# A change to a kernel

A Trainium2 kernel in raw Bass. Each change is traced through the code before it is run; then its result is given, and at the end why.

## The inputs

From the reference program:

~~~python
D_MODEL = 1024
BATCH = 1
SEQ = 512
DEPTH = 1
HG_HEADS = 4
HG_HEAD_K = 128
HG_HEAD_V = 128
HG_KEY = HG_HEADS * HG_HEAD_K
HG_VAL = HG_HEADS * HG_HEAD_V
GLA_HEADS = 4
GLA_HEAD_K = 64
GLA_HEAD_V = 128
GLA_KEY = GLA_HEADS * GLA_HEAD_K
GLA_VAL = GLA_HEADS * GLA_HEAD_V
GLA_GATE_RANK = 16
GLA_GATE_NORMALIZER = 16.0
MIX_WIDTH = HG_VAL + GLA_VAL
IN_SPLITS = (HG_KEY, HG_KEY, HG_VAL, HG_VAL, GLA_KEY, GLA_KEY, GLA_VAL, GLA_GATE_RANK, GLA_VAL)
IN_WIDTH = sum(IN_SPLITS)
CHUNK = 64
PEER_HEADS = 8
PEER_N_KEYS = 128
PEER_N_EXPERTS = PEER_N_KEYS * PEER_N_KEYS
PEER_QUERY_DIM = 256
PEER_HALF = PEER_QUERY_DIM // 2
PEER_TOPK = 16
PEER_BLOCK = 128
EPS = 1e-6
D_MIX = D_MODEL
HEAD_DIM = 64
RET_WIDTH = D_MIX // 2
SB_WIDTH = D_MIX - RET_WIDTH
N_RET_HEADS = RET_WIDTH // HEAD_DIM
N_SB_HEADS = SB_WIDTH // HEAD_DIM
RET_CHUNK = 128
SB_BLOCK = 128
ROPE_BASE = 10000.0
IN_COLS = 4 * RET_WIDTH + 3 * SB_WIDTH
N_KEYS = 128
N_EXPERTS = N_KEYS * N_KEYS
def setup_inputs(seed=0):
    out = dict(first_inputs(seed))
    for name, value in second_inputs(seed + 1).items():
        if name != "x":
            out[name + "_2"] = value
    return out
def setup_inputs(seed=0):
    import zlib
    import numpy as np
    out = dict(_drawn_inputs(seed))
    spreads = {}
    factors = {'hg_lower_logits': 3.486,
     'hg_norm_g': 2.736,
     'sb_q_gain_2': 2.977,
     'sb_k_gain_2': 3.081,
     'gla_norm_g': 3.164,
     'norm2_g': 2.691}
    for name, (base, spread) in spreads.items():
        noise = np.random.default_rng([zlib.crc32(name.encode()), seed]).standard_normal(out[name].shape)
        drawn = base * np.exp(spread * noise) if base else spread * noise
        out[name] = __import__('jax').numpy.asarray(drawn.astype(out[name].dtype))
    for name, factor in factors.items():
        out[name] = (out[name] * factor).astype(out[name].dtype)
    return out
~~~

## The kernel

This version passes the check below. Parts that the changes do not touch are left out, as marked.

~~~python
from contextlib import ExitStack
import numpy as np
import concourse.bass as bass
from concourse import mybir
F32 = mybir.dt.float32
BF16 = mybir.dt.bfloat16
U32 = mybir.dt.uint32
I32 = mybir.dt.int32
ALU = mybir.AluOpType
ACT = mybir.ActivationFunctionType
AX_X = mybir.AxisListType.X
P = 128
D = 1024
KC = D // P
SEQ = 512
NT = SEQ // P
# ... lines 17 to 93 left out
def unit_table():
    short = [FIRST_UNITS + (e + 1) * SHORT_UNITS // (EARLY - AHEAD) for e in range(EARLY - AHEAD)]
    done, table = 0.0, []
    for e in range(EARLY - AHEAD, NKEY - 2):
        blocks = 1 + (e + AHEAD < NKEY)
        pe = 3.45 * blocks + 0.37 * (batches_due(e) - batches_due(e - 1))
        other = 0.53 + 1.69 * (spreads_due(e) - spreads_due(e - 1)) + 1.25 * (pieces_due(e) - pieces_due(e - 1))
        done += max(0.0, min(pe - other, pe - 1.28 * blocks))
# ... lines 102 to 110 left out
CHUNKS = 7 * NT
# ... lines 112 to 115 left out
def bank_of(n):
    return 0 if ALONE <= n < CHUNKS else n % 2
def uses(b, n):
    return sum(bank_of(m) == b for m in range(n))
def chunks_of_head(h):
    return [c for c in (ALONE + 1 + 2 * h, ALONE + 2 + 2 * h) if c < CHUNKS]
# ... lines 122 to 132 left out
    def next(self, sem, by=1):
        self.n[sem.name] = self.n.get(sem.name, 0) + by
        self.eng.wait_ge(sem, self.n[sem.name])
def build(nc, a, out, mod_dram, x_dram, two_pi):
    with ExitStack() as ctx:
# ... lines 138 to 141 left out
        psum = ctx.enter_context(nc.psum_tensor("psum", [P, 8 * 512], F32))[:, :]
        ps = [psum[:, n * 512:(n + 1) * 512] for n in range(8)]
        x = sb("x", NT * D).rearrange("p (t d) -> p t d", t=NT)
        hn = sb("hn", NT * D).rearrange("p (t d) -> p t d", t=NT)
# ... lines 146 to 155 left out
        srow = sb("srow", 1024)
# ... lines 157 to 165 left out
        v1 = part(big, 36, 16).rearrange("p (m t n) -> p m t n", m=2, t=NT)
        sg1 = modm[:, 0:4096].rearrange("p (m t n) -> p m t n", m=2, t=NT)
# ... lines 168 to 172 left out
        glow = srow[0:16, 512:1024]
# ... lines 174 to 180 left out
        hn_, x_ = [v.rearrange("p t d -> p (t d)") for v in (hn, x)]
# ... lines 182 to 201 left out
        vb = [rows[:, 0, :], rows[:, 1, :], srow, part(tmp, 0, 4)]
# ... lines 203 to 243 left out
        z_bank = [ps[1], ps[4], ps[5]]
        stay = [part(big, 8 * n, 8).rearrange("p (j n) -> p j n", j=NT) for n in range(2)]
        wide_sq = part(tmp, 10, 2)
        near = [x_[:, b * 2048:(b + 1) * 2048].rearrange("p (j n) -> p j n", j=NT) for b in range(2)]
# ... lines 248 to 276 left out
        mod_row = srow[0:1, 512:1024]
# ... lines 278 to 293 left out
        pj_free = [sem(f"projection_read{b}") for b in range(2)]
        tr_done = sem("transposed")
        tr_free = [sem(f"transposed_read{b}") for b in range(2)]
        src_ready = sem("to_transpose")
# ... lines 298 to 312 left out
        pv_used = sem("values_read")
# ... lines 314 to 358 left out
        def tr_bank(n):
            return ps[(6 if 24 <= n < 28 else 2) + n % 2]
# ... lines 361 to 370 left out
        def _(sp):
# ... lines 372 to 388 left out
            def set_x_aside(layer):
                sp.wait_ge(src_ready, 12 if layer == 0 else 40)
# ... lines 391 to 414 left out
            with nc.allow_non_contiguous_dma(reason="a few hundred values, one to a partition"):
# ... lines 416 to 418 left out
            with nc.allow_non_contiguous_dma(reason="a few hundred values, one to a partition"):
# ... lines 420 to 428 left out
            sp.dma_start(srow[:, 0:128], a["hg_norm_g"].partition_broadcast(P)).then_inc(cst_in, 16)
            sp.dma_start(srow[:, 128:256], a["gla_norm_g"].partition_broadcast(P)).then_inc(cst_in, 16)
# ... lines 431 to 441 left out
            sp.wait_ge(src_ready, NT)
# ... lines 443 to 461 left out
            sp.wait_ge(pv_used, 8)
# ... lines 463 to 486 left out
            sp.dma_start(srow[:, 0:512], a["ret_norm_gain_2"].partition_broadcast(P)).then_inc(row_in, 16)
            sp.dma_start(srow[:, 512:576], a["sb_q_gain_2"].partition_broadcast(P)).then_inc(row_in, 16)
            sp.dma_start(srow[:, 576:640], a["sb_k_gain_2"].partition_broadcast(P)).then_inc(row_in, 16)
            sp.dma_start(srow[:, 640:704], a["sb_out_gain_2"].partition_broadcast(P)).then_inc(row_in, 16)
            sp.dma_start(lev_[:, 0:3 * P], a["c_sticks"]).then_inc(row_in, 16)
            sp.wait_ge(src_ready, 16)
# ... lines 493 to 503 left out
            sp.wait_ge(pv_used, 8 + 16)
# ... lines 505 to 520 left out
        def _(pe):
            seen = Seen(pe)
            n_out, n_tr, n_sec = [0], [0], [0]
            def next_bank():
# ... lines 525 to 527 left out
                if uses(b, n):
                    pe.wait_ge(pj_free[b], uses(b, n))
                return ps[b]
# ... lines 531 to 560 left out
            def transpose_tile(t):
                seen.next(src_ready)
                for b in range(2):
                    transpose4([hn[:, t, (4 * b + c) * P:(4 * b + c + 1) * P] for c in range(4)])
# ... lines 565 to 568 left out
            def mixed_to_queries():
                base = n_tr[0] // 2
                w = [section() for s in range(2)]
                def turn_tile(t):
                    seen.next(src_ready)
                    for b in range(2):
                        transpose4([hn[:, t, (4 * b + c) * P:(4 * b + c + 1) * P] for c in range(4)])
# ... lines 576 to 592 left out
            def queries(layer):
                pe.wait_ge(keys_in, 16 * (2 + layer))
                def scores_of(m, behind):
                    n = n_out[0] - 1 - behind
                    pe.wait_ge(pj_free[bank_of(n)], uses(bank_of(n), n + 1))
                    if m >= 4:
                        pe.wait_ge(sc_used, 32 * layer + m - 3)
                    for t in range(2):
                        last = nc.tensor.matmul(ps[4 + m % 4][:, t * P:(t + 1) * P], qst[m % 2][:, t * P:(t + 1) * P],
                                                keysT[:, m % 16, :], start=True, stop=True)
                    last.then_inc(sc_done, 1)
                for half, tokens in enumerate((slice(2 * P, 4 * P), slice(0, 2 * P))):
                    for s in range(4):
                        w = section()
                        for c in range(4):
                            m = 16 * half + 4 * s + c
# ... lines 609 to 616 left out
            def first_product(layer, e):
# ... lines 618 to 621 left out
                for k in range(KC):
                    last = nc.tensor.matmul(ps[4 + e % 2][:, 0:ND], ub[e % UV][:, k, :], hT[:, k, ND:SEQ],
# ... lines 624 to 634 left out
            def turn_picks(layer, n):
                pe.wait_ge(picks_ready, len(DENSE) * layer + n + 1)
                for r, v in enumerate((ia[n], ib[n], gate[:, DENSE[n] * SLOTS:(DENSE[n] + 1) * SLOTS])):
                    last = nc.tensor.transpose(ps[6 + n][:, r * P:(r + 1) * P], v, ident)
                last.then_inc(picks_turned, 1)
            def gates_of_batch(layer, q, n):
# ... lines 641 to 653 left out
                for j in range(BATCH):
                    t = n % 4 * BATCH + j
                    for r in range(3):
                        last = nc.tensor.matmul(ps[6 + n // 4 % 2][:, t * QA:(t + 1) * QA], hit[:, j, :],
# ... lines 658 to 666 left out
                    first_product(layer, e)
            def dense_experts(layer):
                for n in range(BATCHES):
                    gates_of_batch(layer, 0, n)
                    for e in range(blocks_before(n), blocks_before(n + 1)):
                        first_product(layer, e)
                for e in range(NKEY):
                    if EARLY <= e + AHEAD < NKEY:
                        first_product(layer, e + AHEAD)
                    second_product(layer, e)
                    for n in range(batches_due(e - 1), batches_due(e)):
                        gates_of_batch(layer, 1 + n // BATCHES, n % BATCHES)
            pe.wait_ge(ident_in, 16)
            transpose_tokens()
            first_w = [None]
            def chunk(i):
                if i % NT == 0:
                    first_w[0] = section()
                w, bank, c = first_w[0], next_bank(), slice(i % NT * P, (i % NT + 1) * P)
                for k in range(KC):
                    lhs, rhs = (w[:, k, c], hT[:, k, :]) if i // NT in (0, 1, 3) else (hT[:, k, c], w[:, k, :])
                    last = nc.tensor.matmul(bank, lhs, rhs, start=k == 0, stop=k == KC - 1)
                last.then_inc(pj_done, 1)
            def ada_row(n):
                pe.wait_ge(ada_used, 4 * (n + 1))
                if n:
                    pe.wait_ge(ada_copied, n)
                nc.tensor.matmul(ps[7][0:1, :], ones[:, 0:1], ada_sum[n % ADA_SUMS], start=True, stop=True).then_inc(ada_done, 1)
            for i in range(ALONE + 1):
                chunk(i)
                if i == 1:
                    pe.wait_ge(cst_in, 16 * 11)
                    for k in range(KC):
                        last = nc.tensor.matmul(ps[4][0:16, :], w_low[:, k, :], hT[:, k, :], start=k == 0, stop=k == KC - 1)
                    last.then_inc(low_done, 1)
                if i == 2:
                    seen.next(low_copied)
                    for c in range(2):
                        last = nc.tensor.matmul(ps[5 + c], w_up[:, c * P:(c + 1) * P], glow, start=True, stop=True)
                    last.then_inc(low_done, 1)
                for n in ROWS_AFTER.get(i, ()):
                    ada_row(n)
            def mix1(g, h, prt):
                if h >= 1:
                    pe.wait_ge(far_copied, h)
                q256, q128 = qk[0][prt], qk[1][prt]
                nc.tensor.matmul(ps[2][:, 0:256], q256[:, 0:P], q256[:, 256:512], start=True, stop=True)
                nc.tensor.matmul(ps[2][:, 256:512], q256[:, P:2 * P], q256[:, 256:512], start=True, stop=True)
                nc.tensor.matmul(ps[3][:, 0:P], q128[:, 0:P], q128[:, P:2 * P], start=True, stop=True)
                nc.tensor.matmul(ps[3][:, P:2 * P], q128[:, 2 * P:3 * P], q128[:, 3 * P:4 * P], start=True, stop=True)\
                    .then_inc(far_done, 1)
                for t in range(NT):
                    n = h * NT + t
                    if n >= 2:
                        pe.wait_ge(st_ready, n - 1)
                    tt = slice(t * P, (t + 1) * P)
                    for l in range(NLEV):
                        lhs, rhs = (qk[2 + l], qk[2 + l]) if l < NLEV - 1 else (kT[:, g, :], qT[:, g, :])
                        last = nc.tensor.matmul(ps[4 + 2 * (n % 2) + l // 4][:, (l % 4) * P:(l % 4 + 1) * P],
                                                lhs[prt][:, tt], rhs[prt][:, tt], start=True, stop=True)
                    last.then_inc(lev_done, 1)
            def values(h, st, v_of, width, first=False, bank=ps[0]):
                if not first:
                    seen.next(pv_used)
                for t in range(NT):
                    for j in range(t + 1):
# ... lines 733 to 743 stand in the diff
            pe.wait_ge(ada_copied, 12)
            for h, (g, prt) in enumerate(of_group):
# ... lines 746 to 757 stand in the diff
            dense_experts(0)
            def project_tile(w, t):
                bank = next_bank()
                for k in range(KC):
                    last = nc.tensor.matmul(bank, hT[:, k, t * P:(t + 1) * P], w[:, k, :], start=k == 0, stop=k == KC - 1)
                last.then_inc(pj_done, 1)
            def tiles_to_mixer():
                pe.wait_ge(ga_copied, QUARTERS * WIDES)
                w = section()
                for t in GATHERED:
                    transpose_tile(t)
                    transposes_read()
                    if t == 0:
                        pe.wait_ge(x_ready, 3)
                    project_tile(w, t)
                pe.wait_ge(x_ready, NT)
                turn_one()
                for t in DENSE:
                    transpose_tile(t)
                transposes_read()
                for t in DENSE:
                    project_tile(w, t)
                    turn_one()
                turn_one()
            def project_and_turn():
                w = section()
                for t in range(NT):
                    project_tile(w, t)
                    if t:
                        turn_one()
                turn_one()
            n_turn = [0]
            def turn_one():
                r = rt[n_turn[0] % 2]
                n_turn[0] += 1
                seen.next(src_ready)
                transpose4([r[:, c * P:(c + 1) * P] for c in range(4)])
            tiles_to_mixer()
            project_and_turn()
            project_tokens()
            project_tokens()
            project_and_turn()
            project_and_turn()
            project_tokens()
            transposes_read()
            for b in range(2):
                pe.wait_ge(pj_free[b], uses(b, n_out[0]))
            for h in range(8):
                prt = heads[h % 2]
                for j in range(NT):
                    n = h * NT + j
                    if n >= 4:
                        pe.wait_ge(wt_ready, n - 3)
                    nc.tensor.matmul(ps[4 + n % 4][:, 0:SEQ - j * P], rkT[prt, h // 2, j * P:(j + 1) * P],
                                     rqT[prt, h // 2, j * P:SEQ], start=True, stop=True).then_inc(z_done, 1)
                if h >= 1:
                    pe.wait_ge(wt_ready, h * NT)
                    values(h - 1, st1[(h - 1) % 2], lambda j: rv[:, j, (h - 1) * 64:h * 64], 64, first=h == 1)
            pe.wait_ge(wt_ready, 8 * NT)
            values(7, st1[1], lambda j: rv[:, j, 448:512], 64)
            def score(h, j, bank, start, stop):
                prt = heads[h % 2]
                return nc.tensor.matmul(bank[:, 0:SEQ - j * P], skT[prt, h // 2, j * P:(j + 1) * P],
                                        sqT[prt, h // 2, j * P:SEQ], start=start, stop=stop)
            def stick_values(h):
                pe.wait_ge(wt_ready, STICKS + NT * (h + 1))
                values(8 + h, st1[h % 2], lambda i: sv[:, i, h * 64:(h + 1) * 64], 64, False)
            for n in range(STICKS + LOOK):
# ... lines 826 to 831 left out
                if m >= 0:
# ... lines 833 to 835 left out
                    bank = ps[6 + m % 2]
# ... lines 837 to 844 left out
            seen.next(pv_used)
# ... lines 846 to 850 left out
        def _(act):
            seen, step, steps = Seen(act), Chain(act, c_act), Chain(act, c_spread)
            n_out, n_tr = [0], [0]
            def projected():
# ... lines 855 to 857 left out
                return ps[bank_of(n)], pj_free[bank_of(n)]
# ... lines 859 to 874 left out
            def squares(t):
                nc.scalar.activation(hn[:, t, :], x[:, t, :], ACT.Square, accum_out=ss[:, t:t + 1]).then_inc(ss_done, 1)
            def head_out(h, width, at, done, square=None, summed=0, of=ps[0]):
                act.wait_ge(pv_done, done)
                bank = of[:, 0:NT * width].rearrange("p (t n) -> p t n", t=NT)
                last = nc.scalar.activation(hn[:, :, at + h * width:at + (h + 1) * width], bank, ACT.Copy)
                if square is not None:
                    if summed:
                        act.wait_ge(heads_summed, summed)
                    last = nc.scalar.activation(square.rearrange("p (t n) -> p t n", t=NT), bank, ACT.Square)
                last.then_inc(pv_used, 1)
# ... lines 886 to 896 left out
            def take(i):
                bank, free = projected()
                s, c = divmod(i, NT)
                if s == 0:
                    last = nc.scalar.activation(qT[:, c, :], bank, ACT.Silu)
                elif s == 1:
                    last = nc.scalar.activation(kT[:, c, :], bank, ACT.Sigmoid)
                elif s == 2:
                    last = nc.scalar.activation(v1[:, 0, c, :], bank, ACT.Copy)
                elif s == 3:
                    dst = qT[:, 4 + c, :] if c < 2 else kT[:, 2 + c, :]
                    last = nc.scalar.activation(dst, bank, ACT.Copy, scale=64 ** -0.5 if c < 2 else 1.0)
                elif s == 4:
                    last = nc.scalar.activation(v1[:, 1, c, :], bank, ACT.Copy)
                elif s == 5:
                    last = nc.scalar.activation(sg1[:, 0, c, :], bank, ACT.Copy)
                else:
                    last = nc.scalar.activation(sg1[:, 1, c, :], bank, ACT.Silu)
                last.then_inc(free, 1)
            def modulation(n):
                act.wait_ge(ada_done, n + 1)
                if n:
                    act.wait_ge(ada_stored, 16 * n)
                else:
                    act.wait_ge(low_done, 2)
                nc.scalar.activation(mod_row, ps[7][0:1, :], ACT.Copy).then_inc(ada_copied, 1)
            def low_rank_gates():
                for c in range(2):
                    seen.next(dve_to_act)
                    step(nc.scalar.activation(qk[4 + c], cum[:, 4 + c, :], ACT.Abs))
                    step(nc.scalar.activation(qk[4 + c], qk[4 + c], ACT.Exp, scale=-1.0))
                    nc.scalar.activation(qk[4 + c], qk[4 + c], ACT.Ln, bias=1.0).then_inc(act_to_dve, 1)
            def log_forgets():
                for c in range(4):
                    seen.next(dve_to_act)
                    nc.scalar.activation(qk[c], cum[:, c, :], ACT.Ln).then_inc(act_to_dve, 1)
            n_ex = [0]
            def exponentials(g, count):
                for _ in range(count):
                    seen.next(ex_sub)
                    nc.scalar.activation(ex[n_ex[0] % 3], ex[n_ex[0] % 3], ACT.Exp, scale=1.0 if g < 4 else 1 / 16.0).then_inc(ex_done, 1)
                    n_ex[0] += 1
            for i in range(ALONE + 1):
                take(i)
                if i == 1:
                    seen.next(low_done)
                    nc.scalar.activation(glow, ps[4][0:16, :], ACT.Copy).then_inc(low_copied, 1)
                if i == 3:
                    nc.scalar.preload_act_table_set("natural_log_exp_and_others")
                    low_rank_gates()
                for n in ROWS_AFTER.get(i, ()):
                    modulation(n)
                if i == 8:
                    nc.scalar.preload_act_table_set("natural_log_exp_and_others")
                    log_forgets()
                if i == 10:
                    exponentials(0, 4)
                if i == 11:
                    exponentials(0, NQK - 4)
            act.wait_ge(ada_used, 4 * 12)
            for h in range(8):
                act.wait_ge(far_done, h + 1)
                if h >= 2:
                    act.wait_ge(pv_done, h - 1)
                st = near[h % 2]
                nc.scalar.activation(st[:, 0:2, 256:512], ps[2].rearrange("p (j n) -> p j n", j=2), ACT.Copy)
                nc.scalar.activation(st[:, 0, P:2 * P], ps[3][:, 0:P], ACT.Copy)
                nc.scalar.activation(st[:, 2, 3 * P:4 * P], ps[3][:, P:2 * P], ACT.Copy).then_inc(far_copied, 1)
                g = {0: 1, 1: 2, 2: 3, 3: 4, 5: 5}.get(h, 0)
                if h == 6:
                    act.wait_ge(pj_free[0], uses(0, 6 * NT))
                    for c in range(NT):
# ... lines 969 to 974 stand in the diff
                        exponentials(g, 2)
                    if n == 0 and h >= 1:
# ... lines 977 to 983 stand in the diff
                    for b in range(2):
                        act.wait_ge(pj_free[b], uses(b, n_out[0]))
# ... lines 986 to 991 stand in the diff
                    tile_squares(t)
                    if t + 2 < NT:
                        turn_tile(t + 2)
                    if t >= 2:
                        turn_tile(t - 2)
                for t in range(NT - 2, NT):
                    turn_tile(t)
            act.wait_ge(pv_used, 8)
            mixed_to_queries(0)
            def queries(layer):
                for m in range(33):
                    if m < 32:
                        bank, free = projected()
                        if m >= 2:
                            act.wait_ge(sc_done, 32 * layer + m - 1)
                        nc.scalar.activation(qst[m % 2][:, 0:2 * P], bank[:, 0:2 * P], ACT.Copy).then_inc(free, 1)
                    if m:
                        c = slice((m - 1) % 16 * NKEY, ((m - 1) % 16 + 1) * NKEY)
                        act.wait_ge(sc_done, 32 * layer + m)
                        bank = ps[4 + (m - 1) % 4]
                        if m <= 16:
                            last = nc.scalar.activation(late_scores[:, :, c], bank[:, 0:2 * P].rearrange("p (t n) -> p t n", t=2), ACT.Copy)
                        else:
                            nc.scalar.activation(scores[0][:, c], bank[:, 0:P], ACT.Copy)
                            last = nc.scalar.activation(scores[1][:, c], bank[:, P:2 * P], ACT.Copy)
                        last.then_inc(sc_used, 1)
            def gate_exp(t):
                seen.next(dve_to_act)
                nc.scalar.activation(gate[:, t * SLOTS:(t + 1) * SLOTS], gate[:, t * SLOTS:(t + 1) * SLOTS], ACT.Exp)\
                    .then_inc(act_to_dve, 1)
            def copy_picks(layer, n):
                act.wait_ge(picks_turned, len(DENSE) * layer + n + 1)
                cols = slice(n * P, (n + 1) * P)
                nc.scalar.activation(nibT[:, cols], ps[6 + n][:, P:2 * P], ACT.Copy, scale=-1.0)
                nc.scalar.activation(iaT[:, cols], ps[6 + n][:, 0:P], ACT.Copy)
                nc.scalar.activation(gT[:, cols], ps[6 + n][:, 2 * P:3 * P], ACT.Copy).then_inc(picks_copied, 1)
            def block_gelu(layer, e):
                at = layer * NKEY + e
                if e >= len(zg_first) + ZG:
                    act.wait_ge(blk_summed, at - ZG + 1)
                act.wait_ge(blk_done, at + 1)
                nc.scalar.activation(zg(e), ps[4 + e % 2][:, 0:ND], ACT.Gelu).then_inc(blk_gelu, 1)
            def hit_batch(layer, q, n):
                at = (layer * QUARTERS + q) * BATCHES + n
                if n == 0:
                    act.wait_ge(picks_copied, len(DENSE) * (layer + 1))
                if at >= HITS:
                    act.wait_ge(ga_used, at - HITS + 1)
                for j in range(BATCH):
                    last = nc.scalar.activation(hits[n % HITS][:, j * P:(j + 1) * P], keyno, ACT.Abs,
                                                bias=nibT[:, n * BATCH + j:n * BATCH + j + 1])
                steps(last)
                nc.scalar.activation(hits[n % HITS], hits[n % HITS], ACT.Relu, scale=-1.0, bias=1.0).then_inc(hit_ready, 1)
            def copy_gates(layer, q, m):
                act.wait_ge(ga_used, 4 * ((layer * QUARTERS + q) * WIDES + m + 1))
                if q:
                    act.wait_ge(blk_ready, layer * NKEY + (q - 1) * QA + 2 * m + 2)
                nc.scalar.activation(gates[q % 2][:, :, 2 * m:2 * m + 2, :],
                                     ps[6 + m % 2].rearrange("p (j i a) -> p a j i", a=QA, i=8), ACT.Copy).then_inc(ga_copied, 1)
            def group_gelu(layer, g):
                at = layer * 2 * GROUPS + g
                act.wait_ge(u_free, RING * (at + 1))
                nc.scalar.activation(g8[g % 2], a8[g % 2], ACT.Gelu).then_inc(act_out, 1)
            def first_acts(layer):
                gate_exp(DENSE[0])
                gate_exp(DENSE[1])
# ... lines 1058 to 1154 left out
            for h in range(8):
                head_out(h, 64, 0, 8 + h + 1)
            nc.scalar.preload_act_table_set("natural_log_exp_and_others")
            for n in range(STICKS + LOOK):
# ... lines 1159 to 1167 left out
                if n in (2, 5, 8, 11):
                    seen.next(dve_to_act)
                    act.wait_ge(heads_summed, 8 + n // 3)
                    nc.scalar.activation(wide_sq, hn[:, n // 3, 0:512], ACT.Square).then_inc(ss_done, 1)
# ... lines 1172 to 1175 left out
                if m >= 0:
# ... lines 1177 to 1180 left out
                    if j == 0 and h >= 1:
                        head_out(h - 1, 64, 512, 8 + 8 + h, stick_sq[(h - 1) % 2], 8 + 4 + h - 2 if h >= 3 else 0)
            head_out(7, 64, 512, 8 + 8 + 8, stick_sq[1], 8 + 4 + 6)
            act.wait_ge(pv_used, 8 + 16)
# ... lines 1185 to 1189 left out
        def _(dve):
# ... lines 1191 to 1194 left out
            def spread(v, shape):
                while len(v.shape) < len(shape):
                    v = v.unsqueeze(len(v.shape))
                return v.to_broadcast(shape)
            def projected():
# ... lines 1200 to 1203 left out
                return ps[b], pj_free[b], uses(b, n + 1)
# ... lines 1205 to 1216 left out
            def normed_tile(t, gain, shift=None):
                last = stt(hn[:, t, :], x[:, t, :], rs[:, t:t + 1], gain, ALU.mult, ALU.mult)
                if shift is not None:
                    step(last)
                    last = tt(hn[:, t, :], hn[:, t, :], shift, ALU.add)
                last.then_inc(src_ready, 1)
# ... lines 1223 to 1228 left out
            for t in (2, 3):
                dve.wait_ge(x_in, 16 * NT)
                nc.vector.tensor_tensor_reduce(out=hn[:, t, :], in0=x[:, t, :], in1=x[:, t, :], scale=1.0, scalar=0.0,
# ... lines 1232 to 1262 left out
            def forget(c):
                n = NT + c
                dve.wait_ge(pj_free[n % 2], uses(n % 2, n + 1))
                step(ts(cum[:, c, :], kT[:, c, :], lb3[:, 5, c:c + 1], lb3[:, 4, c:c + 1], ALU.mult, ALU.add))
                ts(kT[:, c, :], cum[:, c, :], -1.0, 1.0, ALU.mult, ALU.add).then_inc(dve_to_act, 1)
            for n in range(12):
                ada_section(n)
                if n == 3:
                    dve.wait_ge(cst_in, 16 * 11)
                    dve.wait_ge(low_done, 2)
                    for c in range(2):
                        ts(cum[:, 4 + c, :], ps[5 + c], bg[:, c:c + 1], None, ALU.add).then_inc(dve_to_act, 1)
# ... lines 1275 to 1305 left out
            assert len(spans) == NQK and spans[2] == 64
            def halves(v, s):
                w = v.rearrange("p (m r s) -> p m r s", r=2, s=s)
                return w[:, :, 0, :], w[:, :, 1, :]
            def exponents(g, l, e):
                s = spans[l]
                if s >= CHUNK:
                    k = s // CHUNK
                    cv = cum[:, g, :].rearrange("p (m r k s) -> p m r k s", r=2, k=k, s=CHUNK)
                    ev = e.rearrange("p (m r k s) -> p m r k s", r=2, k=k, s=CHUNK)
                    ov = offs[:, FAR.index(s), g, :].rearrange("p (m r k) -> p m r k", r=2, k=k)
                    m = SEQ // (2 * s)
                    for r in range(2):
                        o = spread(ov[:, :, r, :], [P, m, k, CHUNK])
                        c = cv[:, :, r, :, :]
                        last = tt(ev[:, :, r, :, :], *((c, o) if r else (o, c)), ALU.subtract)
                    return last
                (ce, co), (ee, eo) = halves(cum[:, g, :], s), halves(e, s)
                edge = spread(ce[:, :, s - 1], [P, SEQ // (2 * s), s])
                tt(ee, edge, ce, ALU.subtract)
                return tt(eo, co, edge, ALU.subtract)
            def decayed(g, l, e):
                seen.next(ex_done)
                (ee, eo), (qe, qo) = halves(e, spans[l]), halves(qk[l], spans[l])
                tt(qe, ee, halves(kT[:, g, :], spans[l])[0], ALU.mult)
                tt(qo, eo, halves(qT[:, g, :], spans[l])[1], ALU.mult).then_inc(qk_ready, 1)
            def head_squares(h):
                dve.wait_ge(pv_used, h + 1)
                nc.vector.tensor_reduce(ss.rearrange("p (t h) -> p t h", t=NT)[:, :, h],
                                        wide_sq.rearrange("p (t n) -> p t n", t=NT), AX_X, ALU.add).then_inc(heads_summed, 1)
            def decays(g, heads_before):
                for l in range(NQK + 1):
                    n = g * NQK + l
                    if l < NQK:
                        if n >= 3:
                            dve.wait_ge(qk_ready, n - 2)
                        exponents(g, l, ex[n % 3]).then_inc(ex_sub, 1)
                    if l >= 1:
                        if l == 1 and heads_before:
                            dve.wait_ge(far_done, heads_before)
                        if l == 3 and heads_before:
                            dve.wait_ge(lev_done, heads_before * NT)
                        decayed(g, l - 1, ex[(n - 1) % 3])
            def near_scores(h, t):
                n = h * NT + t
                dve.wait_ge(lev_done, n + 1)
                if t == 0 and h >= 2:
                    dve.wait_ge(pv_done, h - 1)
                b = 4 + 2 * (n % 2)
                one = psum[:, b * 512:(b + 1) * 512]
                step(nc.vector.copy_predicated(one, among[:, 0:512], psum[:, (b + 1) * 512:(b + 2) * 512]))
                step(nc.vector.copy_predicated(one[:, 0:256], among[:, 512:768], one[:, 256:512]))
                step(nc.vector.copy_predicated(one[:, 0:P], among[:, 768:896], one[:, P:256]))
                tt(near[h % 2][:, t, t * P:(t + 1) * P], one[:, 0:P], causal, ALU.mult).then_inc(st_ready, 1)
            decays(0, 0)
            for h in range(8):
                if h:
                    near_scores(h - 1, 2)
                    near_scores(h - 1, 3)
                near_scores(h, 0)
                near_scores(h, 1)
                if h >= 2:
                    head_squares(h - 2)
                if h in (0, 1, 2, 3, 5):
                    decays(h + 1 if h < 4 else 5, h + 1)
            near_scores(7, 2)
# ... lines 1372 to 1377 stand in the diff
            rstd(8 * NT, P)
# ... lines 1379 to 1390 stand in the diff
                for s in range(2):
                    bank, free, _ = projected()
                    xs = x[:, t, s * SEC:(s + 1) * SEC]
                    dve.wait_ge(x_again[t // 2], 32)
                    tt(xs, xs, bank, ALU.add).then_inc(free, 1)
                seen.next(ss_done)
                rstd(1, D, t)
                normed_tile(t, rows[:, 1, :])
            def top16(step, rows_):
                v, lag = nc.vector, len(rows_) - 1
                for src, values, places in rows_:
                    step(v.max(values[:, 0:8], src), lag)
                yield
                for src, values, places in rows_:
                    step(v.max_index(places[:, 0:8], values[:, 0:8], src), lag)
                yield
                for src, values, places in rows_:
                    step(v.match_replace(src, values[:, 0:8], src, NEG), lag)
                yield
                for src, values, places in rows_:
                    step(v.max(values[:, 8:16], src), lag)
                if len(rows_) > 2:
                    yield
                for src, values, places in rows_:
                    step(v.max_index(places[:, 8:16], values[:, 8:16], src), lag)
            def all_done(step):
                step.eng.wait_ge(step.sem, step.n)
            def head_experts(t, p):
                step = chosen
                yield from top16(step, [(scores[t][:, (4 * p + m) * NKEY:(4 * p + m + 1) * NKEY], tv[:, m, :],
                                         ti[t][:, (4 * p + m) * TOPK:(4 * p + m + 1) * TOPK]) for m in range(4)])
                all_done(step)
                rows_ = tv.rearrange("p (h s) k -> p h s k", s=2)
                for i, count, wide, at in ((0, 1, 16, 0), (1, 3, 8, 16), (4, 4, 4, 40), (8, 8, 1, 56)):
                    shape = [P, 2, count, wide]
                    step(tt(cand[:, :, at:at + count * wide].rearrange("p h (i j) -> p h i j", j=wide),
                            rows_[:, :, 0, i:i + count].unsqueeze(3).to_broadcast(shape),
                            rows_[:, :, 1, 0:wide].unsqueeze(2).to_broadcast(shape), ALU.add), 3)
                yield
                at = [(2 * p + n) * TOPK for n in range(2)]
                all_done(step)
                yield from top16(step, [(cand[:, n, :], bv[t][:, at[n]:at[n] + TOPK], bp[t][:, at[n]:at[n] + TOPK])
                                        for n in range(2)])
                all_done(step)
            def numbers(t, h0, h1):
                step, count = picks, h1 - h0
                at, slots = h0 * TOPK, count * TOPK
                c = slice(at, at + slots)
                by_place = lambda v: v[:, c].rearrange("p (k h) -> p h k", h=count)
                by_head_ = lambda v: v[:, c].rearrange("p (h k) -> p h k", h=count)
                oh = (wide_onehot if count == NH else onehot)[:, 0:slots * TOPK]
                tib4 = tib[:, 2 * at:2 * (at + slots)].rearrange("p (m k h) -> p m k h", m=2, h=count)
                of_ti = ti[t][:, 2 * at:2 * (at + slots)].rearrange("p (h m k) -> p m k h", h=count, m=2)
                step(nc.vector.tensor_copy(tib4, of_ti), 1)
                step(ts(octets[:, c], bp[t][:, c], 3, None, ALU.logical_shift_right), 1)
                step(ts(fours[:, c], bp[t][:, c], 2, None, ALU.logical_shift_right), 1)
                step(ts(row_no[:, c], octets[:, c], -1.0, 0.0, ALU.add, ALU.max))
                step(stt(row_no[:, c], fours[:, c], -6.0, row_no[:, c], ALU.add, ALU.max))
                step(stt(row_no[:, c], bp[t][:, c], -48.0, row_no[:, c], ALU.add, ALU.max))
                yield
                step(ts(row_at[:, c], row_no[:, c], 8.0, 8.0, ALU.mult, ALU.add), 1)
                step(ts(row_to[:, c], row_no[:, c], 4.0, 24.0, ALU.mult, ALU.add), 1)
                step(stt(row_at[:, c], row_no[:, c], 16.0, row_at[:, c], ALU.mult, ALU.min), 1)
                step(stt(row_to[:, c], row_no[:, c], 48.0, row_to[:, c], ALU.add, ALU.min))
                step(tt(row_at[:, c], row_at[:, c], row_to[:, c], ALU.min), 1)
                step(nc.vector.tensor_copy(by_place(of_first), by_head_(row_no)))
                step(tt(by_place(of_second), by_head_(bp[t]), by_head_(row_at), ALU.subtract))
                yield
                for m, (of, dst) in enumerate(((of_first, ia), (of_second, ib))):
                    shape = [P, TOPK, slots // 32, 32]
                    step(tt(oh.rearrange("p (k r s) -> p k r s", k=TOPK, s=32),
                            of[:, c].rearrange("p (r s) -> p r s", s=32).unsqueeze(1).to_broadcast(shape),
                            place_no.unsqueeze(2).to_broadcast(shape), ALU.is_equal))
                    oh4 = oh.rearrange("p (k j h) -> p k j h", k=TOPK, h=count)
                    step(tt(oh4, oh4, tib4[:, m].unsqueeze(2).to_broadcast([P, TOPK, TOPK, count]), ALU.mult))
# ... lines 1466 to 1473 left out
            def start_gates(t):
                for g, v, h in gate_parts(t):
                    last = tt(g, v, v[:, :, 0:1].to_broadcast([P, h.stop - h.start, TOPK]), ALU.subtract)
# ... lines 1477 to 1504 left out
            def at_once(pieces):
                for _ in pieces:
                    pass
            def peer(layer):
                skip(32)
                step(nc.vector.tensor_copy(place_no, iota.unsqueeze(2).to_broadcast([P, TOPK, 32])))
# ... lines 1511 to 1544 left out
                def first_keys(q, m):
# ... lines 1546 to 1550 left out
                    of_keys = lambda v: v.rearrange("p (g t) -> p g t", t=BATCH).unsqueeze(2).to_broadcast(shape)
# ... lines 1552 to 1556 left out
                def second_keys(n):
# ... lines 1558 to 1560 left out
                    tt(hits[n % HITS].rearrange("p (k j) -> p k j", j=BATCH), key_grid,
                       second_no[:, n * BATCH:(n + 1) * BATCH].unsqueeze(1).to_broadcast([P, P, BATCH]), ALU.is_equal)\
# ... lines 1563 to 1583 left out
                for e in range(NKEY):
# ... lines 1585 to 1590 left out
                    for _ in range(pieces_due(e - 1), pieces_due(e)):
# ... lines 1592 to 1640 left out
            def score_rows(layer, g):
                at = layer * 2 * GROUPS + g
                for b in range(RING):
# ... lines 1644 to 1646 left out
                    nc.vector.tensor_tensor_reduce(out=row, in0=row, in1=hn[:, g // GROUPS, :], scale=1.0, scalar=0.0,
# ... lines 1648 to 1680 left out
            def rotated(t):
# ... lines 1682 to 1685 left out
                if n_rt:
                    dve.wait_ge(src_ready, 4 * NT + n_rt)
# ... lines 1688 to 1690 left out
                tt(r4, b4, cos[:, t, :].unsqueeze(1).unsqueeze(1).to_broadcast([P, 8, 2, 32]), ALU.mult)
                tt(t4[:, :, 0, :], b4[:, :, 1, :], nsin[:, t, :].unsqueeze(1).to_broadcast([P, 8, 32]), ALU.mult)
                tt(t4[:, :, 1, :], b4[:, :, 0, :], sin[:, t, :].unsqueeze(1).to_broadcast([P, 8, 32]), ALU.mult)\
                    .then_inc(free, 1)
                dve.wait_ge(free, count)
                tt(r, r, t3, ALU.add).then_inc(src_ready, 1)
# ... lines 1697 to 1712 left out
            step(ts(srow[:, 512:576], srow[:, 512:576], 64 ** -0.5, None, ALU.mult))
            for m in range(2):
                for t in range(NT):
                    bank, free, count = projected()
                    seen.next(ss_done)
                    step(nc.vector.tensor_reduce(ss[:, 0:8], by_head(sq, 8, 64)[0], AX_X, ALU.add))
                    rstd(8, 64)
                    dve.wait_ge(tr_done, 32 + n_rt - 1)
                    dve.wait_ge(src_ready, 4 * NT + n_rt)
                    r = rt[n_rt % 2]
                    n_rt += 1
                    r3, shape = by_head(r, 8, 64)
                    tt(r3, by_head(bank, 8, 64)[0], spread(rs[:, 0:8], shape), ALU.mult).then_inc(free, 1)
                    dve.wait_ge(free, count)
                    g = srow[:, 512 + 64 * m:576 + 64 * m].unsqueeze(1).to_broadcast(shape)
                    tt(r3, r3, g, ALU.mult).then_inc(src_ready, 1)
            skip(NT)
            for h in range(8):
# ... lines 1731 to 1733 left out
                for j in range(NT):
# ... lines 1735 to 1737 left out
                    tt(st1[h % 2][:, j, j * P:SEQ], ps[4 + n % 4][:, 0:wd], dec[h % 2][:, 0:wd], ALU.mult).then_inc(wt_ready, 1)
            def centred(t):
                rv_, rshape = by_head(hn[:, t, 0:512], 8, 64)
# ... lines 1741 to 1744 left out
                step(tt(rg[:, t, :], rg[:, t, :], srow[:, 0:512], ALU.mult))
            def gated(t):
                rv_, rshape = by_head(hn[:, t, 0:512], 8, 64)
                step(tt(rv_, rv_, spread(rs[:, 8 * t:8 * t + 8], rshape), ALU.mult))
                step(tt(hn[:, t, 0:512], hn[:, t, 0:512], rg[:, t, :], ALU.mult))
            def stick_squares(h):
                dve.wait_ge(pv_used, 8 + 8 + h + 1)
                nc.vector.tensor_reduce(ss_sticks.rearrange("p (t h) -> p t h", t=NT)[:, :, h],
                                        stick_sq[h % 2].rearrange("p (t n) -> p t n", t=NT), AX_X, ALU.add).then_inc(heads_summed, 1)
            for n in range(STICKS + LOOK + 1):
                if n in (1, 4, 7, 10):
                    dve.wait_ge(pv_used, 8 + 8)
                    centred(n // 3)
                if n in (3, 6, 9, 12):
                    seen.next(ss_done)
                    t = n // 3 - 1
                    nc.vector.tensor_reduce(ss[:, 8 * t:8 * t + 8], by_head(wide_sq, 8, 64)[0], AX_X, ALU.add).then_inc(heads_summed, 1)
# ... lines 1762 to 1767 left out
                if 0 <= m < STICKS:
# ... lines 1769 to 1773 left out
                    tt(st1[h % 2][:, j, j * P:SEQ], ps[6 + m % 2][:, 0:wd], ab[m % (LOOK + 2)][:, 0:wd], ALU.add).then_inc(w_added, 1)
# ... lines 1775 to 1802 left out
            for t in range(NT):
                sh, sshape = by_head(hn[:, t, 512:1024], 8, 64)
                step(tt(sh, sh, spread(rs[:, 8 * t:8 * t + 8], sshape), ALU.mult))
                tt(sh, sh, srow[:, 640:704].unsqueeze(1).to_broadcast(sshape), ALU.mult).then_inc(src_ready, 1)
# ... lines 1807 to 1818 left out
        def _(pool):
# ... lines 1820 to 1866 left out
~~~

## The check

Each version is built for the chip and then run in the instruction-level simulator with its race detector on. The run must end, and the outputs must be finite and agree with the reference within bounds. A version can fail by a data race, a semaphore race, a deadlock, NaN or inf, wrong values, a read of memory that it has not written, or a refusal by the build. The simulator fills memory that was never written with NaN and refuses most reads of bytes that still belong to an earlier tile.

## Change 1, to the kernel above

~~~diff
--- before.py
+++ after.py
@@ -733,11 +733,11 @@
                         last = nc.tensor.matmul(bank[:, t * width:(t + 1) * width], st[:, j, t * P:(t + 1) * P], v_of(j),
                                                 start=j == 0, stop=j == t)
                 last.then_inc(pv_done, 1)
-            def values1(h):
+            def values1(h, other=False, bank=ps[1]):
                 pe.wait_ge(st_ready, (h + 1) * NT)
                 pe.wait_ge(far_copied, h + 1)
                 m, c = (0, h) if h < 4 else (1, h - 4)
-                values(h, near[h % 2], lambda j: v1[:, m, j, c * P:(c + 1) * P], P, h == 0, ps[1])
+                values(h, near[h % 2], lambda j: v1[:, m, j, c * P:(c + 1) * P], P, h == 0 or other, bank)
             full, heads = slice(0, P), [slice(0, 64), slice(64, P)]
             of_group = [(g, full) for g in range(4)] + [(4 + n // 2, heads[n % 2]) for n in range(4)]
             pe.wait_ge(pj_free[1], uses(1, ALONE))
@@ -746,12 +746,15 @@
                 if h < 4 or h % 2 == 0:
                     seen.next(qk_ready, NQK)
                 mix1(g, h, prt)
+                if h == 7:
+                    values1(6)
+                    values1(7, True, ps[2])
                 for n, i in enumerate(chunks_of_head(h)):
                     chunk(i)
-                    if n == 0 and h >= 1:
+                    if n == 0 and 1 <= h < 7:
                         values1(h - 1)
-            values1(7)
-            seen.next(pv_used)
+            for _ in range(2):
+                seen.next(pv_used)
             mixed_to_queries()
             queries(0)
             first_experts(0)
@@ -969,6 +972,10 @@
                         nc.scalar.activation(sg1[:, 0, c, :], sg1[:, 0, c, :], ACT.Silu)
                 if g:
                     exponentials(g, 5)
+                if h == 7:
+                    head_out(6, P, 0, 7, wide_sq, 6, ps[1])
+                    head_out(7, P, 0, 8, wide_sq, 7, ps[2])
+                    continue
                 for n, i in enumerate(chunks_of_head(h)):
                     take(i)
                     if g and n == 0:
@@ -977,7 +984,6 @@
                         head_out(h - 1, P, 0, h, wide_sq, h - 1, ps[1])
                     if g and n == 0:
                         exponentials(g, 2)
-            head_out(7, P, 0, 8, wide_sq, 7, ps[1])
             def mixed_to_queries(layer):
                 def tile_squares(t):
                     skip(2)
@@ -986,6 +992,7 @@
                     squares(t)
                     root(1, t)
                 root(8 * NT)
+                take(CHUNKS - 1)
                 turn_tile(0)
                 turn_tile(1)
                 for t in range(NT):
@@ -1372,6 +1379,15 @@
             near_scores(7, 3)
             def by_head(v, n, width):
                 return v.rearrange("p (h n) -> p h n", n=width), [P, n, width]
+            def gained(m, t):
+                g = srow[:, m * P:(m + 1) * P].unsqueeze(1).to_broadcast([P, 4, P])
+                part_ = by_head(sg1[:, m, t, :], 4, P)[0]
+                return tt(part_, part_, g, ALU.mult)
+            dve.wait_ge(pj_free[0], uses(0, CHUNKS - 1))
+            for t in range(NT):
+                for m in range(2):
+                    if (m, t) != (1, NT - 1):
+                        step(gained(m, t))
             head_squares(6)
             head_squares(7)
             dve.wait_ge(heads_summed, 8)
@@ -1379,12 +1395,11 @@
             for t in range(NT):
                 hv, shape = by_head(hn[:, t, :], 8, P)
                 step(tt(hv, hv, spread(rs[:, t * 8:t * 8 + 8], shape), ALU.mult))
-                for m in range(2):
-                    half = hn[:, t, m * 512:(m + 1) * 512]
-                    g = srow[:, m * P:(m + 1) * P].unsqueeze(1).to_broadcast([P, 4, P])
-                    step(tt(by_head(half, 4, P)[0], by_head(half, 4, P)[0], g, ALU.mult))
-                    last = tt(half, half, sg1[:, m, t, :], ALU.mult)
-                last.then_inc(src_ready, 1)
+                if t == NT - 1:
+                    dve.wait_ge(pj_free[0], uses(0, CHUNKS))
+                    step(gained(1, t))
+                wide = hn[:, t, :].rearrange("p (m n) -> p m n", m=2)
+                tt(wide, wide, sg1[:, :, t, :], ALU.mult).then_inc(src_ready, 1)
             skip(CHUNKS)
             dve.wait_ge(row_in, 16)
             for t in range(NT):
~~~

### Trace

1. Hunks in order.
 - PE `values1`: gains `other` and `bank`; touches ps[1] or ps[2], and the number of `pv_used` waits.
 - PE head loop: at h == 7, `values1(6)` and `values1(7, True, ps[2])` run before chunk 27. The inner call is limited to `1 <= h < 7`, and two `pv_used` waits follow the loop.
 - ACT head loop: at h == 7, both `head_out` calls run, then `continue`; the trailing `head_out(7, ...)` is removed.
 - ACT `mixed_to_queries`: `take(CHUNKS - 1)` after `root(8 * NT)`.
 - DVE: `gained` multiplies sg1 by srow's gains early, after a `pj_free[0]` wait.
 - DVE tile loop: one multiply over both halves, with a wait for the last chunk at t == 3.

2. The value of ALONE. Its line is left out. NT = 4, so CHUNKS = 28. ACT at h == 6 waits `uses(0, 6 * NT)` before its takes of that head, so chunk 23 must be taken by h = 5, whose chunks are ALONE+11 and ALONE+12. That gives ALONE >= 11. The prologue, `range(ALONE + 1)`, contains `if i == 11`, which agrees. With 12, head 5 has 23 and 24, head 6 has 25 and 26, head 7 only 27. With 11, head 7 would have 26 and 27, and with 13 none. DVE's wait in the changed code treats chunk 27 as the only late one, which fits 12. The value is inferred, not read; the rest uses 12.

3. Do PE's `pv_used` waits still count right? `values1(0)` is first and does not wait. `values1(1)` to `values1(6)` wait for 1 to 6. `values1(7)` skips through `h == 0 or other`. The two trailing `seen.next(pv_used)` wait for 7 and 8. Previously there were seven plus one, also 8, so later calls of `seen.next(pv_used)` keep their numbers.

4. PE at h == 7. `mix1` waits far_copied 7, writes ps[2], ps[3], and the levels to ps[4] to ps[7]; its last level matmuls wait st_ready up to 30. `values1(6)` waits st_ready 28, far_copied 7, pv_used 6, the last from `head_out(5)` at ACT's h = 6. It writes ps[1], and head 5's reader there has finished. `values1(7)` waits st_ready 32 and far_copied 8. DVE supplies st_ready 29 to 32 by `near_scores(7, 0..3)`; the t = 0 call waits pv_done 6, which `values1(5)` gave in PE's h = 6. No circle there.

5. Is ps[2] free for values of head 7? The far scores of head 7 stand in it until ACT copies them. ACT's three copies end with `.then_inc(far_copied, 1)` on the last, and the Trainium skill's PSUM page makes the ScalarE queue strict FIFO. The wait `pe.wait_ge(far_copied, h + 1)` with 8 therefore covers the ps[2] read. After it, the next writer of ps[2] is a transpose, and PE first passes pv_used 8. ACT may read ps[1] while PE writes ps[2]: different banks, so the collision rule does not apply. Each t group completes before the next start flag clears the bank's bits, so the accumulation holds in ps[2] too.

6. ACT at h == 7. It waits far_done 8 and pv_done 6, copies, and raises far_copied to 8. `head_out(6, ..., 7, wide_sq, 6, ps[1])` waits pv_done 7 and heads_summed 6; `head_squares(5)` runs in DVE's h = 7 after pv_used 6. `head_out(7, ..., 8, wide_sq, 7, ps[2])` waits pv_done 8 and heads_summed 7, given by `head_squares(6)`. That DVE call now stands behind the `gained` loop. Could the loop hold it up? It waits `uses(0, 27)` = 6 + 15 = 21, which `take(26)` in ACT's h = 6 supplies. ACT has passed that before head 7, so no cycle. wide_sq is overwritten only after its reduction.

7. Chunk 27. PE's `next_bank()` waits pj_free[0] 21, already there, and writes ps[0]. ACT's `take(27)` stands after `root(8 * NT)`. Root's body is left out; its natural partner is DVE's `rstd(8 * NT, P)`, which comes before DVE's wait for `uses(0, CHUNKS)` = 22. DVE tiles 0 to 2 need only root. Tile 3 waits for `take(27)`, and ACT reaches that before `turn_tile(0)`, so ACT does not first need a src_ready from DVE. PE's first projection, n = 28, waits 22 as well and comes after. This ordering closes the deadlock question. On ACT, n_out is 27 when `take(27)` runs, as no `projected()` was called since 26, and `skip(2)` in `tile_squares` runs later.

8. Does chunk 27's delay expose hT or the weights? hT is rewritten by the mixed transposes, issued on PE after chunk 27 and, by the ACT order in the hunk, copied after `take(27)`, which has seen the product done. The section loader's release lines are left out.

9. What else hung on pv_used 8 meaning that chunk 27 was taken? SP's `sp.wait_ge(pv_used, 8)` precedes left-out lines. near lies in x, whose reads by values 6 and 7 are complete at 8. sg1 was already read by DVE after that point in the old code, so a load over sg1 was not possible there. The other targets cannot be read here.

10. `gained` reads. sg1[:, 0, t] needs its Silu: those run at the start of ACT's h = 6, before `take(26)` on the same FIFO engine, so 21 covers them. sg1[:, 1, 0..2] are chunks 24 to 26, covered too. (1, 3) is excluded, then multiplied after 22. srow[:, 0:256] was loaded under cst_in; DVE waited `16 * 11` before, and the old loop read the same columns with no wait of its own between. mod_row and glow use columns 512 on, which are disjoint. Each piece gets its gain exactly once: seven in the loop, one at t = 3.

11. Final multiply. `wide` is [P, 2, 512] and `sg1[:, :, t, :]` is [P, 2, 512]; both are SBUF tensors from partition 0, legal for VectorE. The row scaling before it goes through `step`, as does each gain, so the same-engine read-after-write hazard that the VectorE page warns about is waited out. The product is hn·rs·(g·silu) in place of (hn·rs·g)·silu, which differs only in rounding. One src_ready per tile remains.

12. Weighing. Counts, banks and orders agree on all printed lines. The riskiest access is head 7's values in ps[2] over its far scores, closed by `pe.wait_ge(far_copied, h + 1)` before and the second `seen.next(pv_used)` after. What remains open is the left-out SP and section code. The forecast is a pass.

Verdict before the run: it passes the check (chance of passing: 85 in 100).

### Result

The version deadlocked.

~~~text
DeadlockException: Deadlock detected!
simulate(): machine quiescent with 28 timeline(s) still parked — deadlock:
  core 0 I-18493: parked on SemWait { wait: SyncWait { sync_type: semaphore, id: 129, ant_name: Some("projected"), wait_mode: sem_ge_imm, wait_value: Some(97), wait_reg: None }, receive_overhead_ns: 8 }
  core 0 I-26559: parked on SemWait { wait: SyncWait { sync_type: semaphore, id: 129, ant_name: Some("projected"), wait_mode: sem_ge_imm, wait_value: Some(97), wait_reg: None }, receive_overhead_ns: 7 }
  core 0 I-32422: parked on SemWait { wait: SyncWait { sync_type: semaphore, id: 156, ant_name: Some("experts_chosen"), wait_mode: sem_ge_imm, wait_value: Some(3), wait_reg: None }, receive_overhead_ns: 8 }
  core 0 I-801: parked on SemWait { wait: SyncWait { sync_type: semaphore, id: 129, ant_name: Some("projected"), wait_mode: sem_ge_imm, wait_value: Some(103), wait_reg: None }, receive_overhead_ns: 0 }
[cut]
~~~

## Trying a fix

The message, cut after four waits, shows two instructions parked on `projected` 97, another on 103, and one on `experts_chosen` 3. Layer 0 likely gives 28 chunks, 8 mixed products and 32 queries; the second mixer likely gives 28 more: 96. So 97 is the first mixed product of layer 1. The change put `take(CHUNKS - 1)` into ACT's `mixed_to_queries(layer)` without testing `layer`. Chunk 27 exists only in layer 0. A later call for layer 1 would make ACT await product 97 before `turn_tile(0)`, while PE likely needs those transpose copies before issuing it. The other two waits likely follow from this. The repair must take chunk 27 once, in layer 0, keeping its late place there. DVE's new wait and `gained` calls stand outside any layer function.

~~~diff
--- before.py
+++ after.py
@@ -993,5 +993,6 @@
                     root(1, t)
                 root(8 * NT)
-                take(CHUNKS - 1)
+                if layer == 0:
+                    take(CHUNKS - 1)
                 turn_tile(0)
                 turn_tile(1)
~~~

Layer 0 keeps the delayed take, which the counts in the message suggest already completed. Layer 1 regains its former order: ACT turns tiles before it asks for a mixed product, so PE can issue number 97, and no extra `projected()` call shifts the bank counts. The patch adds no semaphore or buffer. A race or wrong value that the deadlock hid remains possible, chiefly in left-out section or load code, but the printed lines show none. Chance of passing: 90 in 100.

The patched version passed the check.

The run confirms that the stray take alone caused the deadlock: the one edit cures it, adds no wait and gives up nothing of the change, since the first layer keeps its late chunk 27. No second fault showed; the patched version was not run on a chip. The try's counts per phase and its account of PE's side rest partly on left-out lines, and it marks them as likely. The guard acts only where `layer` is not 0, so the cure also shows that the left-out second call exists.

## Why change 1 failed

The rule comes from the code: `take` calls `projected()`, which claims the next product whatever its argument says, so a take belongs only where PE makes a product for it. Before the change, chunk 27 was taken in ACT's loop over the eight heads, which stands outside any function with a layer argument and so runs once.

A chip, not run, would hang too: the Trainium skill's page "Debugging Trainium Hangs" lists an unsatisfiable set of semaphore waits as a cause of hangs.

The trace in hindsight. Step 7 went wrong. It followed `take(CHUNKS - 1)` through one call and then wrote "This ordering closes the deadlock question." It assumed, without checking, that the enclosing function runs once; "n_out is 27 when `take(27)` runs" holds only in the first layer.

The second call itself is left out, but its existence could be inferred: the function is `def mixed_to_queries(layer):`, it is called as `mixed_to_queries(0)`, `queries(layer)` offsets its waits by `32 * layer`, and ACT waits `pv_used` for `8 + 16` after the second mixer's heads, as it waits for 8 before the first call. Asking what the added line does at layer 1 shows one take too many.

Step 12's "Counts, banks and orders agree on all printed lines" was therefore false. Its "What remains open is the left-out SP and section code" was false too: ACT's left-out call for layer 1 was also open. The recounts of `pv_used` in step 3 and of 21 and 22 in steps 6 and 7 hold for the first layer, and the patched version passes with those lines unchanged.

To carry over. When a one-off consumer of a counted stream is moved into a helper that may be called more than once, as a layer argument suggests, trace every call and recount the stream's producers and consumers at each.
